# A change to a kernel

A Trainium2 kernel in Tile for eight cores. Each change is traced through the code before it is run; then its result is given, and at the end why.

## The inputs

From the reference program:

~~~python
D_MODEL = 1024
BATCH = 1
SEQ = 1024
DEPTH = 1
GRID_W = 64
CTX_LEN = 256
D_RNN = D_MODEL
LRU_BLOCKS = 8
LRU_BLOCK_W = D_RNN // LRU_BLOCKS
LRU_CONV_W = 4
LRU_CONV_LEFT = 2
LRU_C = 8.0
NA_HEADS = 16
HEAD_DIM = 64
D_ATT = NA_HEADS * HEAD_DIM
NA_ROWS = 8
NA_COLS = 16
ROPE_BASE = 10000.0
D_FF = ((8 * D_MODEL // 3 + 127) // 128) * 128
FFN_CONV_W = 3
FFN_CONV_LEFT = 1
N_MOD = 6
EPS = 1e-6
NEG_INF = -1e30
IN_SPLITS = (D_RNN, D_RNN + D_ATT, D_RNN + 2 * D_ATT, 2 * D_RNN + 2 * D_ATT, 2 * D_RNN + 3 * D_ATT, 2 * D_RNN + 3 * D_ATT + D_MODEL)
IN_COLS = 2 * D_RNN + 3 * D_ATT + 2 * D_MODEL
CTX_KV_COLS = D_RNN + 2 * D_ATT
kernel_name = 'hybrid_rglru_natten_dit_block'
_drawn_inputs = setup_float32
def setup_float32(seed: int = 0) -> dict:
    key = jax.random.key(0)
    ks = jax.random.split(key, 32)
    L = DEPTH
    def nrm(k, shape, scale):
        return jax.random.normal(k, shape, jnp.float32) * scale
    a0 = jax.random.uniform(ks[15], (L, 2, D_RNN), jnp.float32, 0.9, 0.999)
    return {
        'x': nrm(ks[0], (BATCH, SEQ, D_MODEL), 1.0),
        'c': nrm(ks[1], (BATCH, D_MODEL), 1.0),
        'ctx': nrm(ks[2], (BATCH, CTX_LEN, D_MODEL), 1.0),
        'c_ctx': nrm(ks[3], (D_MODEL,), 1.0),
        'w_mod': nrm(ks[4], (L, D_MODEL, N_MOD * D_MODEL), 0.5 * D_MODEL ** -0.5),
        'b_mod': nrm(ks[5], (L, N_MOD * D_MODEL), 0.02),
        'norm_mix_g': 1.0 + nrm(ks[6], (L, D_MODEL), 0.02),
        'norm_ffn_g': 1.0 + nrm(ks[7], (L, D_MODEL), 0.02),
        'w_in': nrm(ks[8], (L, D_MODEL, IN_COLS), D_MODEL ** -0.5),
        'lru_conv_w': nrm(ks[9], (L, LRU_CONV_W, D_RNN), LRU_CONV_W ** -0.5),
        'lru_conv_b': nrm(ks[10], (L, D_RNN), 0.02),
        'lru_wa': nrm(ks[11], (L, 2, LRU_BLOCKS, LRU_BLOCK_W, LRU_BLOCK_W), LRU_BLOCK_W ** -0.5),
        'lru_ba': nrm(ks[12], (L, 2, D_RNN), 0.02),
        'lru_wx': nrm(ks[13], (L, 2, LRU_BLOCKS, LRU_BLOCK_W, LRU_BLOCK_W), LRU_BLOCK_W ** -0.5),
        'lru_bx': nrm(ks[14], (L, 2, D_RNN), 0.02),
        'lru_lambda': jnp.log(a0) - jnp.log1p(-a0),
        'q_norm_g': 1.0 + nrm(ks[16], (L, HEAD_DIM), 0.02),
        'k_norm_g': 1.0 + nrm(ks[17], (L, HEAD_DIM), 0.02),
        'na_rpb': nrm(ks[18], (L, NA_HEADS, 2 * NA_ROWS - 1, 2 * NA_COLS - 1), 0.1),
        'w_rnn_out': nrm(ks[19], (L, D_RNN, D_MODEL), D_RNN ** -0.5),
        'w_na_out': nrm(ks[20], (L, D_ATT, D_MODEL), D_ATT ** -0.5),
        'w_out': nrm(ks[21], (L, D_MODEL, D_MODEL), D_MODEL ** -0.5),
        'w_up': nrm(ks[22], (L, D_MODEL, 2 * D_FF), D_MODEL ** -0.5),
        'ffn_conv_w': nrm(ks[23], (L, FFN_CONV_W, 2 * D_FF), FFN_CONV_W ** -0.5),
        'ffn_conv_b': nrm(ks[24], (L, 2 * D_FF), 0.02),
        'w_down': nrm(ks[25], (L, D_FF, D_MODEL), D_FF ** -0.5),
    }
def setup_float32(seed=0):
    import zlib
    import numpy as np
    out = dict(_drawn_inputs(seed))
    spreads = {}
    factors = {'ctx': 4.167,
     'norm_mix_g': 8.0,
     'norm_ffn_g': 8.0,
     'lru_conv_b': 5.432,
     'lru_ba': 8.0,
     'lru_bx': 8.0,
     'q_norm_g': 8.0,
     'k_norm_g': 8.0,
     'na_rpb': 39.143,
     'ffn_conv_b': 8.0}
    for name, (base, spread) in spreads.items():
        noise = np.random.default_rng([zlib.crc32(name.encode()), seed]).standard_normal(out[name].shape)
        drawn = base * np.exp(spread * noise) if base else spread * noise
        out[name] = __import__('jax').numpy.asarray(drawn.astype(out[name].dtype))
    for name, factor in factors.items():
        out[name] = (out[name] * factor).astype(out[name].dtype)
    return out
def setup_inputs():
    return {k: jnp.asarray(v).astype(jnp.bfloat16) for k, v in setup_float32(0).items()}
~~~

## The kernel

This version passes the check below. Parts that the changes do not touch are left out, as marked.

~~~python
import numpy as np
import ml_dtypes
from concourse import mybir, bass
from concourse.libnrt import get_dma_mask_from_physical, logical_to_physical_core_id, PhysicalAddress
A = mybir.AluOpType
AF = mybir.ActivationFunctionType
AX = mybir.AxisListType
BF = mybir.dt.bfloat16
F32 = mybir.dt.float32
ALL = ("core_a", "core_b", "hbm")
EPS = 1e-6
NWARM = 20
BIG = 1e30
def input_shard_spec():
    return {
        "x": (None, ALL, None),
        "c": (None, ALL),
        "ctx": (None, ALL, None),
        "c_ctx": (ALL,),
        "w_mod": (None, ALL, None),
        "lru_conv_w": (None, None, ALL),
        "lru_conv_b": (None, ALL),
# ... lines 23 to 30 left out
class Mem:
    def __init__(self, pool):
        self.pool = pool
        self.placed = []
        self.plan = {}
    def decl(self, name, shape, dt, t0, t1):
        n = 1
        for s in shape[1:]:
            n *= s
        size = n * (4 if dt == F32 else 2)
        size = (size + 63) // 64 * 64
        self.plan[name] = [shape, dt, size, t0, t1, None]
    def _pack(self, order):
        placed, top = [], 0
        for name in order:
# ... lines 46 to 69 left out
    def get(self, name):
        shape, dt, size, t0, t1, off = self.plan[name]
        return self.pool.tile(shape, dt, offset=off, name=name)
def kernel(tc, ins, outs):
    nc = tc.nc
    out = outs[0]
    G = [list(range(8))]
    V, S, P_, T = nc.vector, nc.scalar, nc.gpsimd, nc.tensor
# ... lines 78 to 103 left out
    with tc.sbuf_pool(name="sb", bufs=1) as pool, \
# ... lines 105 to 107 left out
         tc.tile_pool(name="dr", bufs=1, space=bass.MemoryType.DRAM) as dpool:
        M = Mem(pool)
        D = M.decl
        END = 9
# ... lines 112 to 196 left out
        NEARLY = 3
# ... lines 198 to 224 left out
        def g(name):
            if name not in t:
                t[name] = M.get(name)
            return t[name]
        SYNC = mybir.DependencyInfo(mybir.DependencyClass.Sync, mybir.DependencyReason.DATA)
        NOSYNC = mybir.DependencyInfo(mybir.DependencyClass.NoSync, mybir.DependencyReason.DATA)
        def after(inst, *others, sync=True):
            for o in others:
                if o is not None:
                    tc.add_manual_dep(inst.ins, o.ins.name, SYNC if sync else NOSYNC, reason="order")
            return inst
        def ld(out_ap, in_ap, *deps, eng=None):
            return after((eng or nc.sync).dma_start(out=out_ap, in_=in_ap), *deps)
        nc.scalar.preload_act_table_set("natural_log_exp_and_others")
        xt, ct, c2, wm1 = g("xt"), g("ct"), g("c2"), g("wm1")
# ... lines 240 to 244 left out
        ld(wm1[:], ins["w_mod"][0][:, 0:2048])
        pid = nc.sync.partition_id()
        hb = pid & 1
        wv = ins["w_in"][0].rearrange("(k p) (s b c) -> p k s b c", p=128, s=7, b=8)
        def ldwin(s, *deps):
            return ld(g(f"win{s}")[:], wv[:, :, s, bass.ds(pid, 1), :].rearrange("p k b c -> p k (b c)"), *deps)
        ldwin(0)
        ld(ct[:], ins["ctx"][0])
        ident, rotm, blkm, onesm = (consts[:, i] for i in range(4))
        pr0, pr1 = g("pr0"), g("pr1")
        def prow(dst, rows, eng=None):
            r = 0
            for name, n in rows:
                if n:
                    src = ins[name][0]
                    src = src.rearrange("(r c) -> r c", c=128) if len(src.shape) == 1 else src
                    ld(dst[r:r + n, :], src, eng=eng)
                    r += n
                else:
                    src = ins[name][:]
                    ld(dst[r:r + 1, :].rearrange("o (a c) -> o a c", a=2), bass.AP(tensor=src.tensor, offset=src.offset, ap=[[64, 1], [0, 2], [1, 64]]), eng=eng)
                    r += 1
        scr = dpool.tile([1, 1088], BF, name="scr")
# ... lines 268 to 276 left out
        for o, n in ((0, 2), (258, 3), (1285, 1)):
            P_.memset(xrp[:, o:o + n], 0.0)
        send1, send2 = g("send1"), g("send2")
        P_.memset(send1[:, 0:1, :, 0:1], 0.0)
        P_.memset(send1[:, 7:8, :, 129:130], 0.0)
        P_.memset(send2[:, 0:1, 0:1], 0.0)
        P_.memset(send2[:, 7:8, 129:130], 0.0)
        P_.tensor_scalar(rp[:, 1], rp[:, 0, ::-1], -1.0, None, A.mult)
        ld(scr[0:1, 17:1071].rearrange("o (r c) -> (o r) c", c=31), rp[:, 1])
        prow(pr1, [("lru_conv_w", 4), ("lru_conv_b", 1), ("lru_ba", 2), ("lru_bx", 2), ("lru_lambda", 2), ("norm_ffn_g", 8)])
        sc, cf, st, sqj = g("sc"), g("cf"), g("st"), g("sqj")
        V.tensor_scalar(cf[:, 0:2], c2[:], -80.0, None, A.max)
        S.activation(cf[:, 2:4], cf[:, 0:2], AF.Exp, scale=-1.0)
        V.tensor_scalar(cf[:, 2:4], cf[:, 2:4], 1.0, None, A.add)
        V.reciprocal(cf[:, 4:6], cf[:, 2:4])
# ... lines 292 to 294 left out
        V.tensor_tensor(st[:, 2:3], st[:, 0:1], st[:, 1:2], A.add)
        S.activation(st[:, 3:4], st[:, 2:3], AF.Ln, scale=1 / 1024, bias=eps[:, 0:1])
        S.activation(st[:, 4:5], st[:, 3:4], AF.Exp, scale=-0.5)
        xs, cst = g("xs"), g("cst")
        V.tensor_scalar(xs[:], xt[:], st[:, 4:5], None, A.mult)
# ... lines 300 to 302 left out
        pm = pB.tile([128, 512], F32, name="pb")
        gates = []
        for half in range(2):
            pt1 = pC.tile([128, 512], BF, name="pc")
            for k in range(4):
                kk = 4 * half + k
                T.transpose(pt1[:, k * 128:(k + 1) * 128], xs[:, kk * 128:(kk + 1) * 128], ident)
            if half == 0:
                i_ = V.tensor_copy(xsd[half][:].rearrange("p k c -> p (k c)"), pt1[:])
            else:
                i_ = S.activation(xsd[half][:].rearrange("p k c -> p (k c)"), pt1[:], AF.Identity)
            gates.append(i_)
        for b in range(16):
            T.matmul(pm[:, 2 * b:2 * b + 2], wm1[:, b * 128:(b + 1) * 128], sc[:], start=True, stop=True)
        V.tensor_copy(mp1[:], pm[:, 0:32])
        S.activation(sqj[0:32], ct[:], AF.Square, accum_out=st[0:32, 5:6])
        S.activation(st[0:32, 6:7], st[0:32, 5:6], AF.Ln, scale=1 / 1024, bias=eps[0:32, 0:1])
        S.activation(st[0:32, 7:8], st[0:32, 6:7], AF.Exp, scale=-0.5)
        V.tensor_scalar(cst[:], ct[:], st[0:32, 7:8], None, A.mult)
        pt2 = pC.tile([128, 512], BF, name="pc")
        for k in range(8):
            T.transpose(pt2[:, k * 32:(k + 1) * 32], cst[:, k * 128:(k + 1) * 128], ident[0:32, 0:32])
        gates.append(V.tensor_copy(xsd[2][:], pt2[:, 0:256].rearrange("p (k c) -> p k c", k=8)))
        par = g("par")
        pc0 = pC.tile([128, 512], BF, name="pc")
        T.transpose(pc0[:, 0:58], pr0[:], ident[0:58, 0:58])
        V.tensor_copy(par[:, 0:58], pc0[:, 0:58])
        with tc.collective(replica_groups=G, shared_outs=[mg1[:], xld[0][:], xld[1][:], xld[2][:]], sems=4) as cc:
# ... lines 331 to 336 left out
            cc.wait_inc(cc.sems[3], incm, acquire=[mg1[:]])
            for i, buf in enumerate(xld):
                cc.wait_inc(cc.sems[i], incs[i], acquire=[buf[:]])
        pw = pB.tile([128, 512], F32, name="pb")
        for _ in range(NWARM):
            T.matmul(pw[:], ident, consts[:].rearrange("p a b -> p (a b)"), start=True, stop=True)
        ldwin(1, gates[2])
        ldwin(4, gates[2])
# ... lines 345 to 353 left out
        ldwin(2, gates[2])
        gw = g("gw")
        ld(gw[:, 0:2], ins["lru_wa"][0].rearrange("d b k j -> k (d b) j"), gates[2])
        ld(gw[:, 2:4], ins["lru_wx"][0].rearrange("d b k j -> k (d b) j"), gates[2])
        ldwin(3, gates[2])
        ldwin(5, gates[2])
# ... lines 360 to 378 left out
        for k in range(8):
            src = xld[k // 4][:, :, k % 4, :]
            dst = xm[k][:, 256:1280].rearrange("p (r c) -> p r c", r=8)
            if k % 4 == 3:
                S.activation(dst, src, AF.Identity, scale=scx[:, k, 0:1], bias=m1[:, k, 0:1])
            else:
                lastxm = V.tensor_scalar(dst, src, scx[:, k, 0:1], m1[:, k, 0:1], A.mult, A.add)
        for k in range(8):
            lastxm = V.tensor_scalar(xm[k][:, 0:256].rearrange("p (r c) -> p r c", r=8), xld[2][:, :, k, :], scx[:, k, 1:2], m1[:, k, 1:2], A.mult, A.add)
        lc = g("lc")
        P_.tensor_scalar(lc[:, 8:9], qg, -0.125, None, A.mult)
        lastpe = [None]
        def proj(s):
            ps = pA.tile([128, 1024], F32, name="pa")
            w = g(f"win{s}")
            for k in range(8):
                for h in range(2):
                    lastpe[0] = T.matmul(ps[:, h * 512:(h + 1) * 512], w[:, k], xm[k][:, 256 + h * 512:256 + (h + 1) * 512], start=k == 0, stop=k == 7)
            return ps
        def projc(s):
            ps = pB.tile([128, 512], F32, name="pb")
            w = g(f"win{s}")
            for k in range(8):
                T.matmul(ps[:, 0:256], w[:, k], xm[k][:, 0:256], start=k == 0, stop=k == 7)
            return ps
        xc = g("xc")
        qp, kp, qr, kr = g("qp"), g("kp"), g("qr"), g("kr")
        last_norm = [None]
        def headnorm(ps, psc, dst, gain):
            sq, rs = g("sq"), g("rs")
            chunks = [(256, 512), (768, 512)] + ([(0, 256)] if psc is not None else [])
            def src(o, n):
                return ps[:, o - 256:o - 256 + n] if o else psc[:, 0:256]
            for o, n in chunks:
                S.activation(sq[:, o:o + n], src(o, n), AF.Square)
            for o, n in chunks:
                pq = pC.tile([128, 512], F32, name="pc")
                T.matmul(pq[:, 0:n], blkm, sq[:, o:o + n], start=True, stop=True)
                S.activation(rs[:, o:o + n], pq[:, 0:n], AF.Ln, bias=eps[:, 0:1])
                last_norm[0] = S.activation(rs[:, o:o + n], rs[:, o:o + n], AF.Exp, scale=-0.5)
            for o, n in chunks:
                od = o if psc is not None else o - 256
                V.scalar_tensor_tensor(dst[:, od:od + n], src(o, n), gain, rs[:, o:o + n], A.mult, A.mult)
                if o:
                    rope(dst[:, od:od + n], kr if psc is not None else qr, o - 256)
        def rope(src, dst, o):
            uw = g("uw")
            sl = slice(o, o + 512)
            V.tensor_tensor(uw[:, 1, sl], src, cs[:, 1, sl], A.mult)
            V.tensor_tensor(uw[:, 0, sl], src, cs[:, 0, sl], A.mult)
            pq = pC.tile([128, 512], F32, name="pc")
            T.matmul(pq[:], rotm, uw[:, 1, sl], start=True, stop=True)
            V.tensor_tensor(dst[:, sl], pq[:], uw[:, 0, sl], A.add)
        ps = proj(0)
        pc1 = pC.tile([128, 512], BF, name="pc")
        after(T.transpose(pc1[:, 0:19], pr1[:], ident[0:19, 0:19]), lastpe[0], sync=False)
        after(V.tensor_copy(par[:, 58:77], pc1[:, 0:19]), lastxm, sync=False)
        z = lc[:, 10:12]
        z2 = lc[:, 12:14]
        V.tensor_scalar(z, lam, -1.0, None, A.mult)
        V.tensor_scalar(z2, lam, -1.0, 0.0, A.mult, A.max)
        V.tensor_tensor(z, z, lam, A.max)
        S.activation(z, z, AF.Exp, scale=-1.0)
        S.activation(z, z, AF.Ln, bias=eps[:, 1:2])
        P_.tensor_tensor(z, z, z2, A.add)
        P_.tensor_scalar(lc[:, 0:2], z, -4.0, None, A.mult)
        P_.tensor_scalar(lc[:, 14:16], z, -8.0, None, A.mult)
        P_.tensor_scalar(lc[:, 4:6], ba, 0.5, None, A.mult)
        P_.tensor_scalar(lc[:, 6:8], bx, 0.5, None, A.mult)
        cdiag = g("cdiag")
        for j in range(4):
            lastcd = P_.tensor_scalar(cdiag[:, j], ident, cw[:, j:j + 1], None, A.mult)
        S.activation(xrp[:, 261:1285], ps[:], AF.Identity)
        ps = projc(0)
# ... lines 453 to 456 left out
        psq = proj(4)
        headnorm(psq, None, qp, lc[:, 8:9])
        def conv(o, n, base):
            pq = pB.tile([128, 512], F32, name="pb")
            for j in range(4):
                T.matmul(pq[:, 0:n], cdiag[:, j], xrp[:, base + j:base + j + n], start=j == 0, stop=j == 3)
            S.activation(xc[:, o:o + n], pq[:, 0:n], AF.Identity, bias=cb)
        for o, n, base in ((0, 256, 0), (256, 512, 259), (768, 512, 771)):
            conv(o, n, base)
        for h in range(2):
            for a in range(2):
                sl = slice(a * 64, a * 64 + 64)
                sel = P_.affine_select(out=braw[sl, h, :, 16:64], in_=braw[sl, h, :, 16:64], pattern=[[0, 14], [-1, 48]],
                                 compare_op=A.is_ge, fill=BIG, base=55, channel_multiplier=-1)
                after(sel, lastcd, sync=False)
                P_.affine_select(out=braw[sl, h, :, 0:48], in_=braw[sl, h, :, 0:48], pattern=[[0, 14], [1, 48]],
                                 compare_op=A.is_ge, fill=BIG, base=-56, channel_multiplier=1)
        tabs = {}
        for r0, j in ((0, 7), (2, 5), (4, 3), (12, 3), (14, 1)):
            for h in range(2):
# ... lines 477 to 484 left out
                else:
# ... lines 486 to 488 left out
                    tabs[r0, h] = tb
        fps = {}
        vv = g("vv")
        wv2 = g("win2")
        def vproj(*tiles):
            ps = pB.tile([128, 512], F32, name="pb")
            for i, tt in enumerate(tiles):
                o = 256 + tt * 128 if tt < 8 else (tt - 8) * 128
                for k in range(8):
                    T.matmul(ps[:, i * 128:(i + 1) * 128], xm[k][:, o:o + 128], wv2[:, k], start=k == 0, stop=k == 7)
            fps["v", tiles[0]] = ps, len(tiles)
        def vout(t0):
            ps, nt = fps["v", t0]
            V.tensor_copy(vv[:, t0:t0 + nt], ps[:, 0:128 * nt].rearrange("p (a b) -> p a b", b=128))
        chain = [gates[2], gates[2]]
        def paced(out_ap, in_ap):
            i_ = ld(out_ap, in_ap, chain[0])
            chain[0] = chain[1]
            chain[1] = i_
            return i_
        wsq = {}
        for nm, key in (("wr", "w_rnn_out"), ("wn", "w_na_out"), ("wo", "w_out")):
            v_ = ins[key][0].rearrange("(k p) n -> p k n", p=128)
            for i in range(4):
                paced(g(f"{nm}{i}")[:], v_[:, 2 * i:2 * i + 2])
                wsq[nm, 2 * i] = (f"{nm}{i}", 0)
                wsq[nm, 2 * i + 1] = (f"{nm}{i}", 1)
        def wmat(nm, k):
            a, b = wsq[nm, k]
            return g(a)[:, b]
        wuv = ins["w_up"][0].rearrange("(k p) (a h f c) -> p k h a (f c)", p=128, a=2, h=2, f=11)
        def load_wu(j):
            n = 2 if j < 5 else 1
            for a in range(2):
                paced(g(f"wu{j}")[:, :, a, 0:128 * n], wuv[:, :, bass.ds(hb, 1), a, 256 * j:256 * j + 128 * n].rearrange("p k h c -> p k (h c)"))
        gx = g("gx")
        mmt = g("mm")
        keep = {}
        CH = ((0, 256), (256, 512), (768, 512))
        gps = {}
        def gate_pe(d, c, which):
            o, n = CH[c]
            pq = pB.tile([128, 512], F32, name="pb")
            T.matmul(pq[:, 0:n], gw[:, d + 2 * which], xc[:, o:o + n], start=True, stop=True)
            gps[d, c, which] = pq
        def gate_act(d, c, which):
            o, n = CH[c]
            dst, b = (g(f"ti{d}"), 6 + d) if which else (g(f"tr{d}"), 4 + d)
            i_ = S.activation(dst[:, o:o + n], gps[d, c, which][:, 0:n], AF.Tanh, scale=0.5, bias=lc[:, b:b + 1])
            if d == 0 and c == 0 and not which:
                after(i_, last_norm[0], sync=False)
        def a_act(d):
            S.activation(g(f"a{d}")[:], g(f"tr{d}")[:], AF.Exp, scale=lc[:, d:d + 1], bias=lc[:, d:d + 1])
        def a2_act(d):
            S.activation(mmt[:, d], g(f"tr{d}")[:], AF.Exp, scale=lc[:, 14 + d:15 + d], bias=lc[:, 14 + d:15 + d])
        def clamp(d):
            V.tensor_scalar(mmt[:, d], mmt[:, d], 1.0, None, A.min)
        def tix(d):
            ti = g(f"ti{d}")
            V.scalar_tensor_tensor(ti[:], ti[:], 1.0, xc[:], A.add, A.mult)
        def root(d):
            S.activation(mmt[:, d], mmt[:, d], AF.Sqrt, bias=eps[:, 2:3], scale=-0.25)
            P_.tensor_tensor(mmt[:, d], mmt[:, d], g(f"ti{d}")[:], A.mult)
        def scan(d):
            tr, ti, a_ = g(f"tr{d}"), g(f"ti{d}"), g(f"a{d}")
            b_ = mmt[:, d]
            if d == 0:
                V.tensor_tensor_scan(tr[:], a_[:], b_, 0.0, A.mult, A.add)
            else:
                V.tensor_tensor_scan(tr[:, 0:256][:, ::-1], a_[:, 0:256][:, ::-1], b_[:, 0:256][:, ::-1], 0.0, A.mult, A.add)
                V.tensor_tensor_scan(tr[:, 256:1280][:, ::-1], a_[:, 256:1280][:, ::-1], b_[:, 256:1280][:, ::-1], tr[:, 0:1], A.mult, A.add)
        def yrnn():
            h0, h1 = g("tr0"), g("tr1")
            P_.tensor_tensor(h0[:, 256:1280], h0[:, 256:1280], h1[:, 256:1280], A.add)
            P_.tensor_tensor(send1[:, :, 0, 1:129], h0[:, 256:1280].rearrange("p (a b) -> p a b", a=8), gx[:].rearrange("p (a b) -> p a b", a=8), A.mult)
            P_.tensor_copy(send1[:, 1:8, 0:1, 0:1], send1[:, 0:7, 0:1, 128:129])
            P_.tensor_copy(send1[:, 0:7, 0:1, 129:130], send1[:, 1:8, 0:1, 1:2])
        def fill_pe(s, h, k0, k1):
            w = g(f"win{s}")
            if k0 == 0:
                fps[s, h] = pC.tile([128, 512], F32, name="pc")
            for k in range(k0, k1):
                T.matmul(fps[s, h][:], w[:, k], xm[k][:, 256 + h * 512:256 + (h + 1) * 512], start=k == 0, stop=k == 7)
        def fill_out(s, h):
            ps = fps[s, h]
            if s == 3:
                V.tensor_copy(gx[:, h * 512:(h + 1) * 512], ps[:])
            else:
                i = 1 if s == 5 else 2
                S.activation(send1[:, 4 * h:4 * h + 4, i, 1:129], ps[:].rearrange("p (a b) -> p a b", a=4), AF.Tanh, scale=0.5)
        def gelu():
            S.activation(gx[:], gx[:], AF.Gelu_apprx_tanh)
        def gatehalo():
            P_.tensor_copy(send1[:, 1:8, 1:3, 0:1], send1[:, 0:7, 1:3, 128:129])
            P_.tensor_copy(send1[:, 0:7, 1:3, 129:130], send1[:, 1:8, 1:3, 1:2])
        xres, m2 = g("xres"), g("m2")
        def mod2a():
            pm = pC.tile([128, 512], F32, name="pc")
            for b in range(32):
                T.matmul(pm[:, b:b + 1], wm2[:, b * 128:(b + 1) * 128], sc[:, 0:1], start=True, stop=True)
            mp2 = g("mp2")
            V.tensor_copy(mp2[:, 0:32], pm[:, 0:32])
            ptr = pB.tile([128, 1024], BF, name="pb")
            for k in range(8):
                T.transpose(ptr[:, k * 128:(k + 1) * 128], xt[:, k * 128:(k + 1) * 128], ident)
            V.tensor_copy(xres[:, :, 1:129], ptr[:].rearrange("p (k c) -> p k c", k=8))
            P_.tensor_copy(mp2[:, 32:40], xres[:, :, 1])
            P_.tensor_copy(mp2[:, 40:48], xres[:, :, 128])
            mg2 = g("mg2")
            with tc.collective(replica_groups=G, shared_outs=[mg2[:]], sems=1) as cc:
                (r,) = cc.sems
                inc = cc.remote_dma_broadcast_einops(mg2[:], mp2[:], remote_sem=r, repeat="R p f -> S p R f")
                cc.wait_inc(r, inc, acquire=[mg2[:]])
        def mod2b():
            mg2, hsel = g("mg2"), g("hsel")
            V.tensor_reduce(m2[:], mg2[:, :, 0:32].rearrange("p r f -> p f r"), AX.X, A.add)
# ... lines 605 to 614 left out
        def mod2c():
            onesf, diag5, mx5 = g("onesf"), g("diag5"), g("mx5")
            P_.memset(onesf[:], 1.0)
            for hh in range(2):
                pq = pC.tile([128, 512], F32, name="pc")
                for k in range(4):
                    kk = hh * 4 + k
                    V.tensor_scalar(diag5[:, kk % 2], ident, m2[:, 24 + kk:25 + kk], None, A.mult)
                    T.matmul(pq[:, k * 128:(k + 1) * 128], onesf[:], diag5[:, kk % 2], start=True, stop=True)
                V.tensor_copy(mx5[:, hh * 512:(hh + 1) * 512], pq[:])
            fpar = g("fpar")
            pf = pC.tile([128, 512], BF, name="pc")
            T.transpose(pf[:, 0:88], fr0[:], ident[0:88, 0:88])
            V.tensor_copy(fpar[:], pf[:, 0:88].rearrange("p (a b) -> p a b", a=4))
        ast, oN = g("ast"), g("oN")
        cnt = [0]
        st_ = {}
        def geo(n):
            i = n // 2
            r0 = 2 * i
            start = min(max(r0 - 4, 0), 8)
            nl = 576 if 4 <= r0 <= 10 else 512
            return i, n % 2, r0, start, nl, nl + 256
        def Sx(n):
            i, h, r0, start, nl, tot = geo(n)
            ps = pA.tile([128, 1024], F32, name="pa")
            hs = slice(64 * h, 64 * h + 64)
            T.matmul(ps[:, 0:512], qr[hs, i * 128:(i + 1) * 128], kr[hs, start * 64:start * 64 + 512], start=True, stop=True)
            if nl > 512:
                T.matmul(ps[:, 512:576], qr[hs, i * 128:(i + 1) * 128], kr[hs, start * 64 + 512:start * 64 + 576], start=True, stop=True)
            T.matmul(ps[:, nl:tot], qp[hs, i * 128:(i + 1) * 128], kp[hs, 0:256], start=True, stop=True)
            st_[n, "s"] = ps
        def TTR(n):
            i, h, r0, start, nl, tot = geo(n)
            V.tensor_tensor_reduce(g(f"sS{n % 3}")[:, 0:tot], st_[n, "s"][:, 0:tot], tabs[r0, h][:, 0:tot], 1.0, BIG, A.add, A.min, ast[:, i, h:h + 1])
        def EXP(n):
            i, h, r0, start, nl, tot = geo(n)
            S.activation(g(f"pP{n % 3}")[:, 0:tot], g(f"sS{n % 3}")[:, 0:tot], AF.Exp, scale=-1.0, bias=ast[:, i, h:h + 1], accum_out=ast[:, i, 2 + h:3 + h])
        def TR(n):
            i, h, r0, start, nl, tot = geo(n)
            pP = g(f"pP{n % 3}")
            ptp = pB.tile([128, 1024], BF, name="pb")
            srcs = [c * 128 for c in range(4)] + [nl, nl + 128]
            for c in range(6):
                T.transpose(ptp[:, c * 128:(c + 1) * 128], pP[:, srcs[c]:srcs[c] + 128], ident)
            if nl > 512:
                T.transpose(ptp[0:64, 768:896], pP[:, 512:576], ident)
            st_[n, "t"] = ptp
        def CP(n):
            i, h, r0, start, nl, tot = geo(n)
            pT, ptp = g(f"pT{n % 3}"), st_[n, "t"]
            if n % 2 and n >= 11:
                S.activation(pT[:, 0:6], ptp[:, 0:768].rearrange("p (a b) -> p a b", b=128), AF.Identity)
            else:
                V.tensor_copy(pT[:, 0:6], ptp[:, 0:768].rearrange("p (a b) -> p a b", b=128))
            if nl > 512:
                V.tensor_copy(pT[0:64, 6], ptp[0:64, 768:896])
        def PV(n):
            i, h, r0, start, nl, tot = geo(n)
            pT = g(f"pT{n % 3}")
            if h == 0:
                st_[i, "o"] = pC.tile([128, 512], F32, name="pc")
            po = st_[i, "o"]
            for _ in range(WARM.get(n, 0)):
                T.matmul(po[:, 192:512], ident, consts[:].rearrange("p a b -> p (a b)")[:, 0:320], start=True, stop=True)
            oh = po[:, h * 64:(h + 1) * 64]
            vs = [start // 2 + c for c in range(4)] + [8, 9]
            for c in range(6):
                T.matmul(oh, pT[:, c], vv[:, vs[c], h * 64:(h + 1) * 64], start=c == 0, stop=(c == 5 and nl == 512))
            if nl > 512:
                T.matmul(oh, pT[0:64, 6], vv[0:64, start // 2 + 4, h * 64:(h + 1) * 64], start=False, stop=True)
        def FINa(i):
            po, col = st_[i, "o"], ast[:, i]
            V.reciprocal(col[:, 4:6], col[:, 2:4])
            V.tensor_tensor(oN[:, i % 2].rearrange("p (h d) -> p h d", h=2), po[:, 0:128].rearrange("p (h d) -> p h d", h=2),
                            col[:, 4:6].unsqueeze(2).broadcast_to([128, 2, 64]), A.mult)
        def FINb(i):
            pot = st_[i, "o"][:, 128:192].bitcast(BF)
            T.transpose(pot, oN[:, i % 2], ident)
            V.tensor_copy(send2[:, i, 1:129], pot)
            if i > 0:
                P_.tensor_copy(send2[:, i, 0:1], send2[:, i - 1, 128:129])
                P_.tensor_copy(send2[:, i - 1, 129:130], send2[:, i, 1:2])
        def a2a1():
            recv1 = g("recv1")
            with tc.collective(replica_groups=G, shared_outs=[recv1[:]], sems=1) as cc:
                (r,) = cc.sems
                inc = cc.remote_dma_broadcast_einops(recv1[:].rearrange("p r a c -> p r (a c)"), send1[:].rearrange("p r a c -> p r (a c)"),
                                                     remote_sem=r, rearrange="R p S f -> S p R f")
                cc.wait_inc(r, inc, acquire=[recv1[:]])
            for j in range(3):
                load_wu(j)
        WARM = {n: 2 for n in range(12, 16)}
        pe_mid = {c + 3 * d: [(gate_pe, d, c, 0)] for d in range(2) for c in range(3)}
        pe_fill = {c + 3 * d: [(gate_pe, d, c, 1)] for d in range(2) for c in range(3)}
        act_mid = {c + 3 * d: [(gate_act, d, c, 0)] for d in range(2) for c in range(3)}
        act_fill = {c + 3 * d + 1: [(gate_act, d, c, 1)] for d in range(2) for c in range(3)}
        def add(tab, n, *items):
            tab.setdefault(n, []).extend(items)
        add(pe_fill, -1, (vproj, 0, 1, 2, 3), (vproj, 8, 9))
        add(pe_fill, 0, (mod2a,))
        add(pe_fill, 2, (vproj, 4, 5, 6, 7))
        add(pe_fill, 1, (fill_pe, 3, 0, 0, 4))
        add(pe_fill, 3, (fill_pe, 3, 0, 4, 8))
        add(pe_fill, 4, (fill_pe, 3, 1, 0, 4))
        add(pe_fill, 5, (fill_pe, 3, 1, 4, 8))
        add(pe_fill, 6, (fill_pe, 5, 0, 0, 4))
        add(pe_fill, 7, (fill_pe, 5, 0, 4, 8))
        add(pe_fill, 8, (fill_pe, 5, 1, 0, 8))
        add(pe_fill, 9, (fill_pe, 6, 0, 0, 4))
        add(pe_fill, 10, (fill_pe, 6, 0, 4, 8))
        add(pe_fill, 11, (fill_pe, 6, 1, 0, 4))
        add(pe_fill, 12, (fill_pe, 6, 1, 4, 8))
        add(act_fill, 4, (a2_act, 0))
        add(act_fill, 6, (a2_act, 1), (a_act, 0))
        add(act_fill, 8, (fill_out, 5, 0))
        add(act_fill, 9, (fill_out, 5, 1))
        add(act_fill, 11, (fill_out, 6, 0))
        add(act_fill, 13, (fill_out, 6, 1), (gatehalo,), (a2a1,))
        dve_mid = {0: [(vout, 0), (vout, 8)], 3: [(vout, 4)]}
        act_late = {7: [(root, 0), (root, 1), (gelu,), (a_act, 1)]}
        dve_early = {4: [(fill_out, 3, 0)], 6: [(fill_out, 3, 1)], 7: [(clamp, 1)]}
        dve_fill = {3: [(tix, 0)], 4: [(clamp, 0)], 6: [(tix, 1)], 7: [(mod2b,)], 8: [(scan, 0)], 9: [(scan, 1), (yrnn,)]}
        def run(tab, n):
            for f, *args in tab.get(n, ()):
                f(*args)
        with tc.manual_schedule(engines={mybir.EngineType.PE, mybir.EngineType.Activation, mybir.EngineType.DVE}):
            Sx(0)
            Sx(1)
            TTR(0)
            EXP(0)
            run(pe_fill, -1)
            for n in range(17):
                run(act_fill, n)
                run(dve_early, n)
                if n + 1 < 16:
                    TTR(n + 1)
                    EXP(n + 1)
                run(act_late, n)
                if n < 16:
                    TR(n)
                run(pe_mid, n)
                run(act_mid, n)
                run(dve_mid, n)
                if n >= 3 and n % 2 == 1:
                    FINb((n - 3) // 2)
                if n + 2 < 16:
                    Sx(n + 2)
                if n < 16:
                    CP(n)
                if n >= 1:
                    PV(n - 1)
                if n >= 2 and n % 2 == 0:
                    FINa(n // 2 - 1)
                run(pe_fill, n)
                run(dve_fill, n)
            FINb(7)
        recv1 = g("recv1")
        for j in range(3, 6):
            load_wu(j)
        og = [g("og0"), g("og1")]
        t1 = g("t1")
        for mm in range(4):
            pr = pB.tile([128, 512], F32, name="pb")
            for q in range(2):
                m = 2 * mm + q
                for k in range(8):
                    T.matmul(pr[:, q * 130:(q + 1) * 130], wmat("wr", k)[:, m * 128:(m + 1) * 128], recv1[:, k, 0], start=k == 0, stop=k == 7)
            V.scalar_tensor_tensor(t1[:, 2 * mm:2 * mm + 2], recv1[:, 2 * mm:2 * mm + 2, 1], 1.0, pr[:, 0:260].rearrange("p (a b) -> p a b", a=2), A.add, A.mult)
        mod2c()
        recv2 = g("recv2")
        with tc.collective(replica_groups=G, shared_outs=[recv2[:]], sems=1) as cc:
            (r,) = cc.sems
            inc = cc.remote_dma_broadcast_einops(recv2[:], send2[:], remote_sem=r, rearrange="R p S f -> S p R f")
            cc.wait_inc(r, inc, acquire=[recv2[:]])
        for nh in range(2):
            P_.memset(og[nh][:], 0.0)
        wdv = ins["w_down"][0].rearrange("(f p) n -> p f n", p=128)
        for j in range(6):
            n = 2 if j < 5 else 1
            paced(g(f"wd{j}")[:, 0:n], wdv[:, 2 * j:2 * j + n, :])
        t2, mgd, x1 = g("t2"), g("mgd"), g("x1")
        for mm in range(4):
            pn = pC.tile([128, 512], F32, name="pc")
            for q in range(2):
                m = 2 * mm + q
                for k in range(8):
                    T.matmul(pn[:, q * 130:(q + 1) * 130], wmat("wn", k)[:, m * 128:(m + 1) * 128], recv2[:, k], start=k == 0, stop=k == 7)
            V.scalar_tensor_tensor(t2[:], recv1[:, 2 * mm:2 * mm + 2, 2], 1.0, pn[:, 0:260].rearrange("p (a b) -> p a b", a=2), A.add, A.mult)
            V.tensor_tensor(mgd[:, 2 * mm:2 * mm + 2], t1[:, 2 * mm:2 * mm + 2], t2[:], A.add)
        x1r = g("x1r")
# ... lines 806 to 808 left out
        for m in range(8):
            pr = pB.tile([128, 512], F32, name="pb")
# ... lines 811 to 814 left out
        pq = pC.tile([128, 512], F32, name="pc")
        for m in range(8):
            T.matmul(pq[:, 0:130], onesm, sq2[:, m], start=m == 0, stop=m == 7)
        after(nc.scalar.preload_act_table_set("natural_log_exp_and_others"), lsq, sync=False)
        S.activation(rs2[:], pq[:, 0:130], AF.Ln, bias=eps[:, 0:1])
        S.activation(rs2[:], rs2[:], AF.Exp, scale=-0.5)
        for m in range(8):
            V.scalar_tensor_tensor(x1r[:, m], x1[:, m], scf[:, m:m + 1], rs2[:], A.mult, A.mult)
            if m % 2:
                V.tensor_scalar(xn2[:, m], x1r[:, m], m2[:, 8 + m:9 + m], None, A.add)
            else:
                S.activation(xn2[:, m], x1r[:, m], AF.Identity, bias=m2[:, 8 + m:9 + m])
            for e in range(2):
                P_.tensor_scalar(xn2[:, m, 129 * e:129 * e + 1], xn2[:, m, 129 * e:129 * e + 1], hmask[:, e:e + 1], None, A.mult)
        x1b, x1t = g("x1b"), g("x1t")
        S.activation(x1b[:], x1[:, :, 1:129], AF.Identity)
        ptx = pB.tile([128, 1024], BF, name="pb")
        for k in range(8):
            T.transpose(ptx[:, k * 128:(k + 1) * 128], x1b[:, k], ident)
        S.activation(x1t[:], ptx[:], AF.Identity)
        prcv, part = g("prcv"), g("part")
# ... lines 836 to 838 left out
        with tc.collective(replica_groups=G, shared_outs=[xnp, prcv[:], og[0][:], og[1][:]], sems=4) as cc:
            def to_partner(dst, src, sem):
                for arm in tc.SwitchCoreId([mybir.EngineType.Pool], n=128):
                    me = arm.logical % 8
                    p1 = PhysicalAddress.from_phys(ph_(arm.logical - me + (me ^ 1)))
                    mk = get_dma_mask_from_physical(arm.pa.phys, p1.phys)
                    n = cc.remote_dma(dst, src, remote_sem=sem, pid=p1.pnc, routing_id=p1.rid, dma_engine_mask=mk)
                    cc.wait_inc(sem, bin(mk).count("1"), acquire=[dst])
            to_partner(xnp, xn2, cc.sems[0])
            NF = 5
            jobs = [(f, 0, 1) for f in range(NF)] + [(f, 1, 1) for f in range(NF)] + [(f, 0, 2) for f in range(NF, 11)]
            for ji, (f, s0, ns) in enumerate(jobs):
# ... lines 851 to 853 left out
                for a in range(2):
                    ph = (pB if a == 0 else pC).tile([128, 512], F32, name="pb" if a == 0 else "pc")
# ... lines 856 to 860 left out
                    fi = f + 11 * a
                    S.activation(cvv, pv[:, :, 0:128], AF.Identity, scale=fpar[:, 0, fi:fi + 1], bias=fpar[:, 3, fi:fi + 1])
                    V.scalar_tensor_tensor(cvv, pv[:, :, 1:129], fpar[:, 1, fi:fi + 1], cvv, A.mult, A.add)
                    V.scalar_tensor_tensor(cvv, pv[:, :, 2:130], fpar[:, 2, fi:fi + 1], cvv, A.mult, A.add)
# ... lines 865 to 868 left out
            def down(slot, pd, nh, last):
                for f in range(11):
                    T.matmul(pd[:, nh * 512:nh * 512 + 512], hT[:, f, slot], g(f"wd{f // 2}")[:, f % 2, nh * 512:nh * 512 + 512],
                             start=f == 0, stop=last and f == 10)
            pd = pA.tile([128, 1024], F32, name="pa")
            down(1, pd, 0, True)
            V.tensor_copy(part[:, 0:512], pd[:, 0:512])
            down(1, pd, 1, True)
            V.tensor_copy(part[:, 512:768], pd[:, 512:768])
            S.activation(part[:, 768:1024], pd[:, 768:1024], AF.Identity)
            to_partner(prcv[:], part[:], cc.sems[1])
            pd = pA.tile([128, 1024], F32, name="pa")
            down(0, pd, 0, False)
            down(0, pd, 1, False)
            for nh in range(2):
                sl = slice(nh * 512, (nh + 1) * 512)
                T.matmul(pd[:, sl], ident, prcv[:, sl], start=False, stop=True)
                V.tensor_tensor(ofp[:, nh], pd[:, sl], mx5[:, sl], A.mult)
                V.tensor_tensor(oo[:, nh], ofp[:, nh], x1t[:, sl], A.add)
# ... lines 888 to 899 left out
        for nh in range(2):
            sl = slice(nh * 512, (nh + 1) * 512)
            nc.sync.dma_start(out=out[0][:, sl].rearrange("(r p) n -> p r n", p=128), in_=og[nh][:])
~~~

## The check

Each version is built for the chip and then run in the instruction-level simulator with its race detector on. The run must end, and the outputs must be finite and agree with the reference within bounds. A version can fail by a data race, a semaphore race, a deadlock, NaN or inf, wrong values, a read of memory that it has not written, or a refusal by the build. The simulator fills memory that was never written with NaN and refuses most reads of bytes that still belong to an earlier tile. Tile gives a tile its slot at its first write; tiles of one tag take their slots in the order in which the code first writes them, while other ready work may be reordered; a deadlock over slots is found when the kernel is built.

## Change 1, to the kernel above

~~~diff
--- before.py
+++ after.py
@@ -526,17 +526,16 @@
         keep = {}
         CH = ((0, 256), (256, 512), (768, 512))
         gps = {}
-        def gate_pe(d, c, which):
-            o, n = CH[c]
-            pq = pB.tile([128, 512], F32, name="pb")
-            T.matmul(pq[:, 0:n], gw[:, d + 2 * which], xc[:, o:o + n], start=True, stop=True)
-            gps[d, c, which] = pq
-        def gate_act(d, c, which):
-            o, n = CH[c]
-            dst, b = (g(f"ti{d}"), 6 + d) if which else (g(f"tr{d}"), 4 + d)
-            i_ = S.activation(dst[:, o:o + n], gps[d, c, which][:, 0:n], AF.Tanh, scale=0.5, bias=lc[:, b:b + 1])
-            if d == 0 and c == 0 and not which:
-                after(i_, last_norm[0], sync=False)
+        def gate_pe(d, c, pp):
+            pq = (pB if pp else pC).tile([128, 512], F32, name="pb" if pp else "pc")
+            for which in range(2):
+                T.matmul(pq[:, which * 256:which * 256 + 256], gw[:, d + 2 * which], xc[:, c * 256:c * 256 + 256], start=True, stop=True)
+            gps[d, c] = pq
+        def gate_act(d, c):
+            for which, dst, b in ((0, g(f"tr{d}"), 4 + d), (1, g(f"ti{d}"), 6 + d)):
+                i_ = S.activation(dst[:, c * 256:c * 256 + 256], gps[d, c][:, which * 256:which * 256 + 256], AF.Tanh, scale=0.5, bias=lc[:, b:b + 1])
+                if d == 0 and c == 0 and not which:
+                    after(i_, last_norm[0], sync=False)
         def a_act(d):
             S.activation(g(f"a{d}")[:], g(f"tr{d}")[:], AF.Exp, scale=lc[:, d:d + 1], bias=lc[:, d:d + 1])
         def a2_act(d):
@@ -563,10 +562,10 @@
             P_.tensor_tensor(send1[:, :, 0, 1:129], h0[:, 256:1280].rearrange("p (a b) -> p a b", a=8), gx[:].rearrange("p (a b) -> p a b", a=8), A.mult)
             P_.tensor_copy(send1[:, 1:8, 0:1, 0:1], send1[:, 0:7, 0:1, 128:129])
             P_.tensor_copy(send1[:, 0:7, 0:1, 129:130], send1[:, 1:8, 0:1, 1:2])
-        def fill_pe(s, h, k0, k1):
+        def fill_pe(s, h, k0, k1, pp=0):
             w = g(f"win{s}")
             if k0 == 0:
-                fps[s, h] = pC.tile([128, 512], F32, name="pc")
+                fps[s, h] = (pB if pp else pC).tile([128, 512], F32, name="pb" if pp else "pc")
             for k in range(k0, k1):
                 T.matmul(fps[s, h][:], w[:, k], xm[k][:, 256 + h * 512:256 + (h + 1) * 512], start=k == 0, stop=k == 7)
         def fill_out(s, h):
@@ -689,9 +688,9 @@
             V.tensor_tensor(oN[:, i % 2].rearrange("p (h d) -> p h d", h=2), po[:, 0:128].rearrange("p (h d) -> p h d", h=2),
                             col[:, 4:6].unsqueeze(2).broadcast_to([128, 2, 64]), A.mult)
         def FINb(i):
-            pot = st_[i, "o"][:, 128:192].bitcast(BF)
-            T.transpose(pot, oN[:, i % 2], ident)
-            V.tensor_copy(send2[:, i, 1:129], pot)
+            T.transpose(st_[i, "o"][:, 128:192].bitcast(BF), oN[:, i % 2], ident)
+        def FINc(i):
+            V.tensor_copy(send2[:, i, 1:129], st_[i, "o"][:, 128:192].bitcast(BF))
             if i > 0:
                 P_.tensor_copy(send2[:, i, 0:1], send2[:, i - 1, 128:129])
                 P_.tensor_copy(send2[:, i - 1, 129:130], send2[:, i, 1:2])
@@ -704,37 +703,35 @@
                 cc.wait_inc(r, inc, acquire=[recv1[:]])
             for j in range(3):
                 load_wu(j)
-        WARM = {n: 2 for n in range(12, 16)}
-        pe_mid = {c + 3 * d: [(gate_pe, d, c, 0)] for d in range(2) for c in range(3)}
-        pe_fill = {c + 3 * d: [(gate_pe, d, c, 1)] for d in range(2) for c in range(3)}
-        act_mid = {c + 3 * d: [(gate_act, d, c, 0)] for d in range(2) for c in range(3)}
-        act_fill = {c + 3 * d + 1: [(gate_act, d, c, 1)] for d in range(2) for c in range(3)}
+        WARM = {n: 2 for n in range(9, 16)}
+        pe_fill, act_fill, dve_fill, dve_mid, act_late = {}, {}, {}, {}, {}
         def add(tab, n, *items):
             tab.setdefault(n, []).extend(items)
+        order = [(d, c) for d in range(2) for c in range(5)]
         add(pe_fill, -1, (vproj, 0, 1, 2, 3), (vproj, 8, 9))
+        add(dve_mid, 0, (vout, 0), (vout, 8))
         add(pe_fill, 0, (mod2a,))
+        for j, (d, c) in enumerate(order):
+            add(pe_fill, j // 2, (gate_pe, d, c, j % 2))
+            add(act_fill, j // 2 + 1, (gate_act, d, c))
         add(pe_fill, 2, (vproj, 4, 5, 6, 7))
-        add(pe_fill, 1, (fill_pe, 3, 0, 0, 4))
-        add(pe_fill, 3, (fill_pe, 3, 0, 4, 8))
-        add(pe_fill, 4, (fill_pe, 3, 1, 0, 4))
-        add(pe_fill, 5, (fill_pe, 3, 1, 4, 8))
-        add(pe_fill, 6, (fill_pe, 5, 0, 0, 4))
-        add(pe_fill, 7, (fill_pe, 5, 0, 4, 8))
-        add(pe_fill, 8, (fill_pe, 5, 1, 0, 8))
-        add(pe_fill, 9, (fill_pe, 6, 0, 0, 4))
-        add(pe_fill, 10, (fill_pe, 6, 0, 4, 8))
-        add(pe_fill, 11, (fill_pe, 6, 1, 0, 4))
-        add(pe_fill, 12, (fill_pe, 6, 1, 4, 8))
+        add(dve_mid, 3, (vout, 4))
+        add(pe_fill, 5, (fill_pe, 3, 0, 0, 8))
+        add(pe_fill, 6, (fill_pe, 3, 1, 0, 8))
+        add(pe_fill, 7, (fill_pe, 5, 0, 0, 8, 1), (fill_pe, 5, 1, 0, 8))
+        add(pe_fill, 8, (fill_pe, 6, 0, 0, 8))
+        add(pe_fill, 9, (fill_pe, 6, 1, 0, 8))
         add(act_fill, 4, (a2_act, 0))
         add(act_fill, 6, (a2_act, 1), (a_act, 0))
-        add(act_fill, 8, (fill_out, 5, 0))
-        add(act_fill, 9, (fill_out, 5, 1))
-        add(act_fill, 11, (fill_out, 6, 0))
-        add(act_fill, 13, (fill_out, 6, 1), (gatehalo,), (a2a1,))
-        dve_mid = {0: [(vout, 0), (vout, 8)], 3: [(vout, 4)]}
-        act_late = {7: [(root, 0), (root, 1), (gelu,), (a_act, 1)]}
-        dve_early = {4: [(fill_out, 3, 0)], 6: [(fill_out, 3, 1)], 7: [(clamp, 1)]}
-        dve_fill = {3: [(tix, 0)], 4: [(clamp, 0)], 6: [(tix, 1)], 7: [(mod2b,)], 8: [(scan, 0)], 9: [(scan, 1), (yrnn,)]}
+        add(act_late, 7, (root, 0), (root, 1), (gelu,), (a_act, 1))
+        add(act_fill, 8, (fill_out, 5, 0), (fill_out, 5, 1))
+        add(act_fill, 9, (fill_out, 6, 0))
+        add(act_fill, 10, (fill_out, 6, 1), (gatehalo,), (a2a1,))
+        add(dve_fill, 4, (tix, 0), (clamp, 0))
+        add(dve_fill, 6, (fill_out, 3, 0), (clamp, 1), (tix, 1))
+        add(dve_mid, 7, (fill_out, 3, 1))
+        add(dve_fill, 7, (mod2b,), (scan, 0))
+        add(dve_fill, 8, (scan, 1), (yrnn,))
         def run(tab, n):
             for f, *args in tab.get(n, ()):
                 f(*args)
@@ -746,22 +743,21 @@
             run(pe_fill, -1)
             for n in range(17):
                 run(act_fill, n)
-                run(dve_early, n)
                 if n + 1 < 16:
                     TTR(n + 1)
                     EXP(n + 1)
+                run(dve_mid, n)
                 run(act_late, n)
                 if n < 16:
                     TR(n)
-                run(pe_mid, n)
-                run(act_mid, n)
-                run(dve_mid, n)
+                if n + 2 < 16:
+                    Sx(n + 2)
                 if n >= 3 and n % 2 == 1:
                     FINb((n - 3) // 2)
-                if n + 2 < 16:
-                    Sx(n + 2)
                 if n < 16:
                     CP(n)
+                if n >= 3 and n % 2 == 1:
+                    FINc((n - 3) // 2)
                 if n >= 1:
                     PV(n - 1)
                 if n >= 2 and n % 2 == 0:
@@ -769,6 +765,7 @@
                 run(pe_fill, n)
                 run(dve_fill, n)
             FINb(7)
+            FINc(7)
         recv1 = g("recv1")
         for j in range(3, 6):
             load_wu(j)
~~~

### Trace

1. Hunks in order.
- `gate_pe(d, c, pp)` and `gate_act(d, c)`: one PSUM tile holds both gates of a 256-column chunk. The tag is "pb" or "pc" by `pp`, and there are five chunks per direction.
- `fill_pe(..., pp=0)`: optional "pb" tag.
- `FINb` is split: the transpose into `po[:, 128:192]` stays, and `FINc` does the copy into `send2` plus the halo copies.
- `WARM` covers n = 9..15. The tables are rebuilt: gates at 0..4, fills at 5..9, `a2a1` at 10.
- Loop: `dve_mid` runs before `act_late`, `Sx(n+2)` before `FINb`, `FINc` after `CP`. `pe_mid`, `act_mid` and `dve_early` are gone, and `FINc(7)` ends the block.

2. Gate geometry. Chunks c = 0..4 cover columns 0:256 up to 1024:1280, which is all of `xc`, `tr`, `ti`. The PSUM columns are 0:256 and 256:512 in fp32, so 2 KiB, one bank. `gw[:, d + 2 * which]` is the old index, and biases 4+d and 6+d are unchanged. The second matmul has `start=True` in the bank of the first. Does that hurt? The Trainium skill's PSUM page says a first matmul clears bits, not data, and neither half accumulates. Both values stand.

3. Does ScalarE read half 0 while TensorE writes half 1? Both matmuls precede both activations in code, and Tile orders any same-bank pair of two engines within one tile. No collision is left.

4. Slots. The pool lines are left out. Sx(0) and Sx(1) are live together at two banks each, so pA uses four banks. Two slots each for pB and pC fill the other four; this count is taken below as the tight case. Slots come from the free pool at the first write.
- pB before n=0: vproj(0..3), vproj(8,9). At n=0 `TR(0)` takes the slot that `vout 0` frees; DVE meets `vout` after TTR(1), which needs nothing of TensorE behind Sx(1). Then mod2a's `ptr` and gate (0,1) follow, on the slots freed by vout 8 and CP(0).
- n=1: TR(1) takes ptr's or the gate's slot; both readers (the xres copy, gate_act(0,1)) come ahead of anything that needs TR(1). Gate (0,3) needs gate_act(0,1) or CP(1), both already queued.
- n=2: TR(2), gate (1,0), then vproj(4..7). The last uses CP(2)'s slot. At n=3 gate_act(1,0) and `vout 4` precede CP(3), so TR(3) gets a slot.

5. pC trips, where `po` lives from PV(2i) to FINc(i).
- n=0: mod2a's `pm`, gate (0,0). n=1: PV(0)'s po on pm's slot, gate (0,2) on the slot freed by gate_act(0,0).
- n=2: gate (0,4) wants a slot while po of pair 0 is still held until n=3. Is this a deadlock? The gate (0,2) tile is released by `gate_act` at act_fill 2, and the free pool gives that slot. A strict alternation of slots would point at po instead, with FINb(0) behind it on TensorE, but the allocation is described as a free pool. This is the riskiest claim.
- n=3: FINb(0), FINc(0) free po; PV(2) and gate (1,1) claim two free slots. n=4: gate (1,3) takes the slot of (1,1). n=5: FINc(1) frees one, gate_act(1,3) the other; PV(4) and fill(3,0) claim them.
- n=6: fill(3,1) claims fill(3,0)'s slot, whose reader `fill_out 3,0` is in `dve_fill` 6, later in code. DVE reaches it after TTR(7), CP(6), FINa(2), which need TensorE work up to PV(5) only. All of that precedes fill(3,1). No cycle.
- n=7: fill_out(3,1) sits in dve_mid 7, before CP(7); PV(6) and fill(5,1) then have slots, and fill(5,0) uses pB after CP(7). n=8: fill(6,0) takes fill(5,1)'s slot after act_fill 8. n=9: FINc(3) frees po, act_fill 9 frees fill(6,0); PV(8) and fill(6,1) claim them. From n=10 only po tiles remain.

6. Producers of the recurrent chain.
- Gates of d=0 end at j=4, act_fill 3; those of d=1 at j=9, act_fill 5. `a2_act 0` at 4 comes after all of tr0; `a2_act 1` and `a_act 0` at 6 come after tr1.
- `tix 0`, `clamp 0` are at dve_fill 4; `clamp 1`, `tix 1` at dve_fill 6, after a2_act(1). The roots at act_late 7 therefore see clamped `mmt` and finished `ti`, so no square root of an unclamped value arises.
- fill_out(3,0) (dve_fill 6) and fill_out(3,1) (dve_mid 7) precede `gelu` in code. That is why `dve_mid` was moved ahead of `act_late`.
- scan(0) is at 7 after a_act(0) and root; a_act(1) reads tr1 at 7 before scan(1) overwrites it at 8. `yrnn` follows scan(1).

7. Does any engine loop arise around n=7? ACT: EXP(8), root, root, gelu, waiting on DVE fill_out(3,1), which waits on TensorE fill(3,1) of n=6. DVE scan(0) waits on root and the GpSimd product. TensorE's TR(7) needs EXP(7), already past. The order is acyclic.

8. send1 before the exchange: row 0 by yrnn at 8, row 1 at act_fill 8, row 2 at act_fill 9 and 10, then gatehalo, then `a2a1`. All bytes are written before the read, with the memset edges from earlier.

9. Moving `a2a1` from 13 to 10 makes `recv1` and wu0..2 claim their bytes sooner. `_pack` is partly left out, so overlaps cannot be named. Of what was finished by 13 before, xm and win5/win6 now end by n=9 (fill(6,1)); tr, ti, mm end by n=8. Among the other moves, the later ones (the gx fills, tix(0), tr0's first writes) all end by n=7, and FINc stays in its iteration. ti1's first write moves from n=4 to n=3, and no printed reader is confined to that gap.

10. FINb/FINc. FINb(0) at n=3 reads oN[:, 0] from FINa(0) at n=2. FINc reads 128:192 after the transpose, with no write to that tile in between. FINb(7) follows FINa(7) at n=16. The bf16 transpose writes 128 contiguous elements from an aligned word, so each lands in place.

11. WARM from 9: the warm matmuls write po columns 192:512 and precede PV's own group. For odd n they clear bits under head 0's finished sums, and data stays. Head 1 begins with `start`.

12. Sx before FINb: Sx(n+2) needs the pA slot freed by TTR(n), queued an iteration earlier. vv tiles: PV(4) at n=5 first reads tile 4, and vout 4 is at n=3.

13. Weighing. No printed line gives a fault. The riskiest access is gate (0,4)'s claim on pC at n=2, closed by `add(act_fill, j // 2 + 1, (gate_act, d, c))`, which frees (0,2)'s slot ahead of it. A slot deadlock is the leading alternative, with an overlap in the unseen packing next. The expectation is a pass.

Verdict before the run: it passes the check (chance of passing: 80 in 100).

### Result

The version passed the check.

## Why change 1 passed

A near version read memory that it had not written, or went out of bounds:

~~~text
concourse.bass_interp.WorkerFailure: Worker process crashed during simulation: 2 (exit code 1), 3 (exit code 1), 4 (exit code 1), 5 (exit code 1), 6 (exit code 1), 8 (exit code 1)
Worker 2 raised RuntimeError: Attempt to read data for sbuf tensor gx_575 (id: 89) accessed memory that's potentially conflicting with
- wm2_283 (line 72, id: 43)
(The other workers' errors are in this exception's `raised`, and on stderr.)
~~~

From that version to this one:

~~~diff
--- before.py
+++ after.py
@@ -747,6 +747,6 @@
                     TTR(n + 1)
                     EXP(n + 1)
+                run(dve_mid, n)
                 run(act_late, n)
-                run(dve_mid, n)
                 if n < 16:
                     TR(n)
~~~

One place that could break was the move of `fill_out 3,1`. Its `V.tensor_copy(gx[:, h * 512:(h + 1) * 512], ps[:])` is the first write of half 1 of `gx`, and it sits in `dve_mid` 7. `gelu`, which does `S.activation(gx[:], gx[:], AF.Gelu_apprx_tanh)`, sits in `act_late` 7. Tile takes its dependences from the order in which the code writes the accesses, so a read placed before the write gets no edge to it.

The version that passed has `run(dve_mid, n)` ahead of `run(act_late, n)`. Both halves of `gx` are then written before `gelu` reads them; half 0 comes from `dve_fill` 6.

The near version ran `act_late` first. There `gelu` read all of `gx` while half 1 still held earlier bytes. The message names the pair: `gx_575` read over `wm2_283`. So `gx` shares bytes with `wm2`, and the last printed read of `wm2` is in `mod2a` at n=0. The rule that refuses such a read comes from the check.

In the original kernel `dve_mid` also ran after `act_late`, but both `gx` copies stood in `dve_early` 4 and 6, so `gelu` at 7 was covered.

On a chip. No chip run of this version is shown, and a pass in the simulator leaves that open.

The trace in hindsight. The forecast was right. Step 6 decided it: it put both `fill_out 3` copies before `gelu` in code and named the `dve_mid` move as the reason. Step 13 ranked gate (0,4)'s slot as the riskiest access; the near run shows that the `gx` order was a place where a version did fail.

Step 9's list of later moves holds too: the first write of tr0, in `gate_act(0,0)`, moves from `act_mid` 0 to `act_fill` 1.

Step 4's bank split rested on left-out pool lines, and step 9's overlaps on `_pack`. The pass shows that this build has no slot deadlock and no refused read; it does not confirm the slot counts or the offsets themselves.

To carry over. When table entries move between engines' lists in a hand-ordered loop, check that within the same iteration the list holding a buffer's last first-write runs in code before the list holding its first full read.
